# A change to a kernel

A Trainium2 kernel in Tile. Each change is traced through the code before it is run; then its result is given, and at the end why.

## The inputs

From the reference program:

~~~python
D_MODEL = 1024
BATCH = 1
SEQ = 256
DEPTH = 1
D_MIX = D_MODEL
HEAD_DIM = 64
NSA_HEADS = 8
NSA_KV_HEADS = 2
NSA_WIDTH = NSA_HEADS * HEAD_DIM
KV_W = NSA_KV_HEADS * HEAD_DIM
CONV_GROUPS = 8
CONV_WIDTH = D_MIX - NSA_WIDTH
CONV_K = 3
CMP_BLK = 32
CMP_STRIDE = 16
SEL_BLK = 64
SEL_TOPN = 8
WINDOW = 512
Q_BLK = 64
FORCE_SCORE = 1e4
REL_BUCKETS = 32
REL_MAX_DIST = 128
PEER_HEADS = 8
PEER_NKEYS = 128
PEER_EXPERTS = PEER_NKEYS * PEER_NKEYS
PEER_QDIM = 128
PEER_TOPK = 16
PEER_CHUNK = 128
EPS = 1e-6
IN_SIZES = (NSA_WIDTH, KV_W, KV_W, KV_W, KV_W, KV_W, KV_W, NSA_HEADS * 3,
            CONV_WIDTH, CONV_WIDTH, CONV_WIDTH)
IN_COLS = sum(IN_SIZES)
SPLIT_POINTS = tuple(int(v) for v in np.cumsum(IN_SIZES)[:-1])
kernel_name = 'hybrid_nsa_shortconv_peer'
_drawn_inputs = setup_inputs
def setup_inputs(seed: int = 0) -> dict:
    key = jax.random.key(seed)
    ks = jax.random.split(key, 24)
    L, D, dh = DEPTH, D_MODEL, HEAD_DIM
    def nrm(k, shape, s):
        return jax.random.normal(k, shape, jnp.float32) * s
    def gain(k, shape):
        return 1.0 + 0.05 * jax.random.normal(k, shape, jnp.float32)
    return {
        'x': nrm(ks[0], (BATCH, SEQ, D), 1.0),
        'c': nrm(ks[1], (BATCH, D), 1.0),
        'ln_mix_g': gain(ks[2], (L, D)),
        'ln_ffn_g': gain(ks[3], (L, D)),
        'w_mod': nrm(ks[4], (L, D, 6 * D), 0.5 * D ** -0.5),
        'b_mod': nrm(ks[5], (L, 6 * D), 0.02),
        'w_in': nrm(ks[6], (L, D, IN_COLS), D ** -0.5),
        'cmp_pe_k': nrm(ks[7], (L, CMP_BLK, dh), 0.1),
        'cmp_pe_v': nrm(ks[8], (L, CMP_BLK, dh), 0.1),
        'cmp_wk1': nrm(ks[9], (L, CMP_BLK * dh, dh), (CMP_BLK * dh) ** -0.5),
        'cmp_wk2': nrm(ks[10], (L, dh, dh), dh ** -0.5),
        'cmp_wv1': nrm(ks[11], (L, CMP_BLK * dh, dh), (CMP_BLK * dh) ** -0.5),
        'cmp_wv2': nrm(ks[12], (L, dh, dh), dh ** -0.5),
        'conv_w': nrm(ks[13], (L, CONV_K, 1, CONV_WIDTH), CONV_K ** -0.5),
        'norm_attn_g': gain(ks[14], (L, NSA_WIDTH)),
        'norm_conv_g': gain(ks[15], (L, CONV_WIDTH)),
        'w_out': nrm(ks[16], (L, D_MIX, D), D_MIX ** -0.5),
        'peer_wq': nrm(ks[17], (L, D, PEER_HEADS * PEER_QDIM), D ** -0.5),
        'peer_keys': nrm(ks[18], (L, PEER_HEADS, 2, PEER_NKEYS, PEER_QDIM // 2), (PEER_QDIM // 2) ** -0.5),
        'peer_u': nrm(ks[19], (L, PEER_EXPERTS, D), D ** -0.5),
        'peer_v': nrm(ks[20], (L, PEER_EXPERTS, D), PEER_HEADS ** -0.5),
        'rel_table': nrm(ks[21], (REL_BUCKETS, NSA_HEADS), 0.5),
        'ln_final_g': gain(ks[22], (D,)),
    }
def setup_inputs(seed=0):
    import zlib
    import numpy as np
    out = dict(_drawn_inputs(seed))
    spreads = {}
    factors = {'ln_ffn_g': 4.015,
     'cmp_pe_k': 8.0,
     'cmp_pe_v': 3.886,
     'norm_attn_g': 4.927,
     'norm_conv_g': 4.572}
    for name, (base, spread) in spreads.items():
        noise = np.random.default_rng([zlib.crc32(name.encode()), seed]).standard_normal(out[name].shape)
        drawn = base * np.exp(spread * noise) if base else spread * noise
        out[name] = __import__('jax').numpy.asarray(drawn.astype(out[name].dtype))
    for name, factor in factors.items():
        out[name] = (out[name] * factor).astype(out[name].dtype)
    return out
~~~

## The kernel

This version passes the check below. Parts that the changes do not touch are left out, as marked.

~~~python
import math
from contextlib import ExitStack
from itertools import chain, zip_longest
import numpy as np
import concourse.bass as bass
import concourse.tile as tile
from concourse import mybir
from concourse.masks import make_identity
F32 = mybir.dt.float32
F32R = mybir.dt.float32r
F16 = mybir.dt.float16
I32 = mybir.dt.int32
U32 = mybir.dt.uint32
AF = mybir.ActivationFunctionType
OP = mybir.AluOpType
AX = mybir.AxisListType.X
PSUM = bass.MemoryType.PSUM
DRAM = bass.MemoryType.DRAM
T = 256
D = 1024
KT_ = 8
H = 8
NE = 128
XA = 74
EPS = 1e-6
NEG = -1e30
FREE = 1.3
GSC = 2.0 ** 15
(V_C, V_G1, V_G2, V_SH1, V_SC1, V_SH2, V_SC2) = range(0, 56, 8)
V_GA, V_GC, V_CW = 56, 60, 64
NVEC = 76
def layer(nc, tc, d, dbg=None):
    V, S, G, E, Q = nc.vector, nc.scalar, nc.gpsimd, nc.tensor, nc.sync
    es = ExitStack()
    def pool(name, bufs=1, space=None, stack=es, side=None):
        kw = {"space": space} if space is not None else {}
        if side:
            kw["side"] = side
        return stack.enter_context(tc.tile_pool(name=name, bufs=bufs, **kw))
    def show(name, ap):
        if dbg and name in dbg:
# ... lines 42 to 47 stand in the diff
    def weights(src, n=D):
        raw = wst.tile([128, n], F32, name="wraw", bufs=4)
        Q.dma_start(raw, src)
        return raw
    def split(raw, name="w", p=wst, bufs=3):
        n = raw.shape[1]
        hi = p.tile([128, n], F32R, name=name + "hi", tag=name + "hi", bufs=bufs)
        lo = p.tile([128, n], F32R, name=name + "lo", bufs=bufs)
        if act_busy[0]:
            act_busy[0] -= 1
            V.tensor_copy(hi, raw)
        else:
            S.copy(hi, raw)
        V.tensor_sub(lo, raw, hi.bitcast(F32))
        return hi, lo
    win, wv = d["win"], d["wv"]
# ... lines 64 to 69 stand in the diff
    act_busy = [0]
    def ahead(n=3):
        while order and len(ready) < n:
            src, w = order.pop(0)
            ready.append(split(weights(src, w)))
    def next_weights():
        ahead()
        return ready.pop(0)
    hs = ExitStack()
    hp_ = pool("hT", stack=hs, side="right")
    fs = ExitStack()
    f = pool("front", stack=fs)
    aw = pool("awork", stack=fs)
# ... lines 83 to 88 stand in the diff
    oneh = f.tile([33, 384], F32, name="oneh")
    S.dma_start(oneh, d["oneh"])
    S.preload_act_table_set("natural_log_exp_and_others")
    ones = const.tile([128, 128], F32, name="ones")
    V.memset(ones, 1.0)
    ident = const.tile([128, 128], F32, name="ident")
    make_identity(nc, ident)
    def rstd_steps(out, sums, n, name, rest=None, p=None):
        w = sums.shape[1]
        t = (p or aw).tile([128, 4, w], F32, name=name, bufs=1)
        V.tensor_scalar(t[:, 0], sums, 1.0 / n, EPS if rest is None else rest, op0=OP.mult, op1=OP.add)
        S.activation(t[:, 1], t[:, 0], AF.Ln)
        S.activation(t[:, 2], t[:, 1], AF.Exp, scale=-0.5)
        yield
        if w == 1:
            V.scalar_tensor_tensor(t[:, 3], t[:, 2], t[:, 0], t[:, 2], op0=OP.mult, op1=OP.mult)
# ... lines 105 to 107 left out
        yield
        V.tensor_scalar(t[:, 3], t[:, 3], -0.5, 1.5, op0=OP.mult, op1=OP.add)
        yield
        V.tensor_mul(out, t[:, 2], t[:, 3])
        yield
    def rstd(*args):
        for _ in rstd_steps(*args):
            pass
    cact = const.tile([128, KT_], F32, name="cact")
    ct = f.tile([128, KT_], F32, name="ct")
    S.activation(ct, vec[:, V_C:V_C + 8], AF.Exp, scale=-1.0)
    V.tensor_scalar(ct, ct, 1.0, None, op0=OP.add)
    V.reciprocal(ct, ct)
# ... lines 121 to 141 stand in the diff
        for n in range(2):
            p = psp.tile([128, 512], F32, name=tag, bufs=2)
            mm(p, ones, acc[:, n * 512:(n + 1) * 512], True, True)
# ... lines 145 to 229 stand in the diff
        return p
    KT = f.tile([128, 528], F32, name="KT")
    vc = f.tile([64, 64], F32, name="vc")
    cw1 = [f.tile([128, 16, 64], F32, name="cw1%d" % s, tag="wohi", bufs=4) for s in range(2)]
    cw2 = f.tile([64, 2, 64], F32, name="cw2")
    Ys = []
    for s in range(2):
        Y = f.tile([128, 4, 144], F32, name="Y%d" % s)
        G.memset(Y, 0.0)
        p = project()
        Q.dma_start(Y[:, 2, 0:16], d["pe"][:, s])
        pv = p.rearrange("p (t a) -> p a t", a=2)
        for g in range(2):
            for a in range(2):
                S.copy(Y[a * 64:(a + 1) * 64, g, 0:128], pv[g * 64:(g + 1) * 64, a])
        Ys.append(Y)
        if s == 0:
            for i in range(2):
                Q.dma_start(cw1[i], d["cw1"][:, i])
            Q.dma_start(cw2, d["cw2"])
    def compress(s):
        hp = ps.tile([64, 4, 2, 16], F32, name="pt", bufs=1)
# ... lines 252 to 257 stand in the diff
        V.tensor_scalar(t[:, 0], z[:, 0:2, 0], z[:, 2, 0, 0:1], None, op0=OP.add)
# ... lines 259 to 272 stand in the diff
                mm(p[g * 64:(g + 1) * 64, 0:16], cw2[:, 0], hid[:, g, 0:16], True, True)
            S.copy(KT[:, 0:16], p[:, 0:16])
# ... lines 275 to 301 stand in the diff
                wh, wl = (w[:, kk * 280:(kk + 1) * 280] for w in (whi, wlo))
                mm(pv[a], hh, wh, k + kk == 0, False)
# ... lines 304 to 311 stand in the diff
    G.iota(rowi, pattern=[[0, 1]], base=0, channel_multiplier=1, allow_small_or_imprecise_dtypes=True)
    V.tensor_scalar(rowi, rowi, 31.0, None, op0=OP.is_ge)
    V.tensor_scalar(gate[:, 0, 0:24:3], gate[:, 0, 0:24:3], rowi, None, op0=OP.mult)
    mc = [f.tile([128, 4, T], F32R, name="mchi"), f.tile([128, 4, T], F32R, name="mclo")]
    sums = [f.tile([128, T], F32, name="sumc"), f.tile([128, T], F32, name="suma")]
    def square(i, c, src):
        if c == 0:
            S.activation(sums[i], src, AF.Square)
        else:
# ... lines 321 to 347 stand in the diff
            mm(p[:, a:a + 1], sums[i][:, a * 128:(a + 1) * 128], ones[:, 0:1], True, True)
# ... lines 349 to 481 stand in the diff
    i2T = gp.tile([128, T], F16, name="i2T")
    gT = [gp.tile([128, T], F16, name="gThi"), gp.tile([128, T], F16, name="gTlo")]
    iot = gp.tile([128, 128, 4], F16, name="iot")
    Ba = pool("Ba").tile([128, T // 4, XA, 4], F32, name="Ba")
    ps = pool("psg", space=PSUM)
    tk = ExitStack()
    k = pool("topk", stack=tk)
    kps = pool("pstk", space=PSUM, stack=tk)
    iof = k.tile([128, 128, 4], F32, name="iof")
    G.iota(iof, pattern=[[1, 128], [0, 4]], base=0, channel_multiplier=0, allow_small_or_imprecise_dtypes=True)
    V.tensor_copy(iot, iof)
# ... lines 493 to 499 stand in the diff
            p = [kps.tile([128, 2, 128], F32, name="pk", bufs=2) for s in range(2)]
            for a in range(2):
                for s in range(2):
                    half = slice(s * 64, (s + 1) * 64)
                    mm(p[s][:, a], q[half, a * 128:(a + 1) * 128], pk[half, h], True, True)
            for s in range(2):
                S.copy(sco[:, :, h, s], p[s])
        q = None
        for h in range(H):
            whi, wlo = next_weights()
            p = kps.tile([128, T], F32, name="pq", bufs=2)
            for kk in range(KT_):
                prod3(p, whi, wlo, kk, kk, kk == 0, kk == KT_ - 1)
# ... lines 513 to 515 left out
            S.copy(q, p)
            yield
        yield
        score(q, H - 1)
    def topk():
        v = k.tile([128, 16, 2, 16], F32, name="tv")
        ix = k.tile([128, 16, 2, 16], U32, name="tix")
        lo8, hi8 = slice(0, 8), slice(8, 16)
# ... lines 524 to 583 left out
        for th in range(16):
# ... lines 585 to 588 left out
            yield 1.10
            V.tensor_reduce(eid[:, th], e, axis=AX, op=OP.add)
            yield 1.80
# ... lines 592 to 594 left out
        for a in range(2):
            ts = slice(a * 128, (a + 1) * 128)
            p = kps.tile([128, 2, 128], F32, name="pk", bufs=2)
            E.transpose(p[:, 0], eid[:, a * 8:(a + 1) * 8].rearrange("p h j -> p (h j)"), ident)
            E.transpose(p[:, 1], w[:, a * 8:(a + 1) * 8].rearrange("p h j -> p (h j)"), ident)
            V.tensor_copy(ei[:, 0, ts], p[:, 0])
            ws = k.tile([128, 128], F32, name="ws", bufs=2)
            V.tensor_scalar(ws, p[:, 1], GSC, None, op0=OP.mult)
            V.tensor_copy(gT[0][:, ts], ws)
            V.tensor_sub(gT[1][:, ts], ws, gT[0][:, ts])
# ... lines 605 to 608 left out
        yield 0.90
    def gelu_tile(B, j):
        whi, wlo = next_weights()
        p = ps.tile([128, T], F32, name="ps", bufs=2)
        for kk in range(KT_):
            prod3(p, whi, wlo, kk, kk, kk == 0, kk == KT_ - 1)
# ... lines 615 to 621 stand in the diff
        mod_rows(acc, bias, bias, kps, "pq")
        V.tensor_scalar(bias, bias, 1.0 / GSC, None, op0=OP.mult)
        G.dma_start(gt2d, bias)
        yield 0.6
    gt2d = dram.tile([128, D], F32, name="gt2d")
    steps, gates = topk(), last_gate()
    for h, _ in enumerate(queries()):
        if h == H:
            gelu_tile(Ba, 0)
        if h > 1:
            next(steps)
            next(steps)
            next(steps)
    show("sco", sco)
    free = 0.0
    for i in range(1, XA):
        gelu_tile(Ba, i)
        free += FREE
        if i % 6 == 5:
            free -= next(gates, 0.0)
        while free > 0:
            free -= next(steps, 1.0)
    for _ in chain(steps, gates):
        pass
# ... lines 646 to 649 left out
    acc = [[ops.tile([128, 512], F32, name="acc%d%d" % (a, n)) for n in range(2)] for a in range(2)]
# ... lines 651 to 653 left out
    class Gate:
        def __init__(self, B, e0, n):
            self.B, self.e0, self.n = B, e0, n
            self.tb, self.hot, self.sums = 0, None, None
        def onehots(self):
# ... lines 659 to 661 left out
            ts, n, e0 = slice(self.tb * 8, self.tb * 8 + 8), self.n, self.e0
# ... lines 663 to 700 left out
    def split_acts(i):
# ... lines 702 to 704 left out
        src = B[:, :, j:j + 2, :].rearrange("p b e t -> p e b t")
# ... lines 706 to 713 left out
    def out_tile(i, acts, w, a, ns=(0, 1)):
        (ah, al), (vh, vl) = acts, w
        ts = slice(a * 128, (a + 1) * 128)
# ... lines 717 to 719 left out
    gate = Gate(Ba, 0, XA)
# ... lines 721 to 732 left out
    gate = Gate(Bb, XA, NE - XA)
    gate.onehots()
    for i in range(0, NE - 2, 2):
        gate.multiply()
        later = split_acts(i + 2)
# ... lines 738 to 749 left out
        if i == XA - 4:
# ... lines 751 to 755 left out
            lnf = fin.tile([128, D], F32, name="lnf")
            Q.dma_start(x1, x1d)
            Q.dma_start(g2, gt2d)
            row_bias(2, lnf)
            S.preload_act_table_set("natural_log_exp_and_others")
    w = [next_weights() for _ in range(3)]
    last = list(zip((NE - 3, NE - 2, NE - 1), (acts, later, later), w))
    for tiles, a, n in ((last[:2], 0, 0), (last[:2], 0, 1), (last[2:], 0, 0), (last[2:], 0, 1), (last, 1, 0), (last, 1, 1)):
        for i, t, wt in tiles:
            out_tile(i, t, wt, a, (n,))
    ms = fin.tile([128, 2, 8], F32, name="ms")
    y = fin.tile([128, 2, D], F32, name="y")
    def residual(a, n, c0=0, c1=512):
        cs = slice(n * 512 + c0, n * 512 + c1)
        t = fin.tile([128, c1 - c0], F32, name="ft%d" % c0)
        V.tensor_mul(t, acc[a][n][:, c0:c1], g2[:, cs])
        yield
        V.tensor_add(x1[:, a, cs], x1[:, a, cs], t)
        yield
    def squares(a, i, c0, c1, out):
        S.activation(out[:, :c1 - c0], x1[:, a, c0:c1], AF.Square, accum_out=ms[:, a, i:i + 1])
    def gather(a, i):
        V.tensor_scalar(ms[:, a, 4 + i:5 + i], ms[:, a, i:i + 1], 1.0 / D, ms[:, a, 3 + i:4 + i] if i else EPS,
                        op0=OP.mult, op1=OP.add)
    def norm(a, i):
# ... lines 781 to 789 stand in the diff
    run(residual(0, 1))
    squares(0, 1, 512, 1024, acc[0][1])
    G.tensor_mul(y[:, 0, 512:], x1[:, 0, 512:], lnf[:, 512:])
    gather(0, 0)
    res, nrm = residual(1, 0), norm(0, 1)
    next(res)
    next(nrm)
    next(res)
    squares(1, 0, 0, 512, acc[0][0])
    G.tensor_mul(y[:, 1, :512], x1[:, 1, :512], lnf[:, :512])
    ra, rb = residual(1, 1, 0, 256), residual(1, 1, 256, 512)
    next(nrm)
    next(ra)
    next(nrm)
    next(rb)
    next(nrm)
    next(ra)
    squares(1, 1, 512, 768, acc[0][1])
    gather(1, 0)
    next(rb)
    squares(1, 2, 768, 1024, acc[0][0])
    r0, r1 = ms[:, 0, 7:8], ms[:, 1, 7:8]
    V.tensor_scalar(y[:, 0, :512], y[:, 0, :512], r0, None, op0=OP.mult)
    store(0, Q, 0, 512)
# ... lines 814 to 837 left out
def _layout(x, c, ln_mix_g, ln_ffn_g, w_mod, b_mod, w_in, cmp_pe_k, cmp_pe_v, cmp_wk1, cmp_wk2, cmp_wv1, cmp_wv2,
# ... lines 839 to 848 left out
    vec = np.concatenate([col(np.asarray(c)[0]), col(ln_mix_g[0]), col(ln_ffn_g[0]), col(bm[0]), col(bm[1]),
# ... lines 850 to 855 left out
    wo = np.asarray(w_out)[0]
    wo = np.concatenate([wo[:512][perm], wo[512:]], axis=0).reshape(8, 128, 1024)
# ... lines 858 to 879 left out
~~~

## The check

Each version is built for the chip and then run in the instruction-level simulator with its race detector on. The run must end, and the outputs must be finite and agree with the reference within bounds. A version can fail by a data race, a semaphore race, a deadlock, NaN or inf, wrong values, a read of memory that it has not written, or a refusal by the build. The simulator fills memory that was never written with NaN and refuses most reads of bytes that still belong to an earlier tile. Tile gives a tile its slot at its first write; tiles of one tag take their slots in the order in which the code first writes them, while other ready work may be reordered; a deadlock over slots is found when the kernel is built.

## Change 1, to the kernel above

~~~diff
--- before.py
+++ after.py
@@ -42,6 +42,7 @@
             Q.dma_start(dbg[name], ap)
     def mm(out, lhsT, rhs, start, stop):
         E.matmul(out, lhsT, rhs, start=start, stop=stop)
+    es.enter_context(tc.manual_schedule())
     const = pool("const")
     dram = pool("dram", space=DRAM)
     wst = pool("wst")
@@ -64,6 +65,7 @@
     order = [(win[i], D) for i in (4, 5, 0, 1, 2, 3, 6, 7)]
     order += [(wv[:, k * 280:(k + 2) * 280], 560) for k in range(0, KT_, 2)]
     order += [(win[i + c], D) for c in range(4) for i in (16, 12, 8)]
+    order += [(d["w_out"][k], D) for k in range(3)]
     order += [(d["wq"][h], D) for h in range(H)] + [(d["ut"][i], D) for i in range(NE)]
     order += [(d["v"][i], D) for i in range(NE)]
     ready = []
@@ -83,6 +85,9 @@
     ps = pool("psf", space=PSUM, stack=fs)
     vec = const.tile([128, NVEC], F32, name="vec")
     S.dma_start(vec, d["vec"])
+    xn = f.tile([128, 2, D], F32, name="x")
+    for a in range(2):
+        Q.dma_start(xn[:, a], d["x"][a * 128:(a + 1) * 128])
     rel = f.tile([33, H], F32, name="rel")
     V.memset(rel, NEG)
     S.dma_start(rel[:32], d["rel"])
@@ -121,21 +126,21 @@
     V.tensor_mul(cact, vec[:, V_C:V_C + 8], ct)
     def mod_tile(j, k):
         return d["w_mod"][k * 128:(k + 1) * 128, j * D:(j + 1) * D]
-    def mod_steps(j, acc, eng, load):
-        for k in range(KT_):
-            w = load(mod_tile(j, k))
-            if k == 0:
-                S.activation(acc, w, AF.Copy, scale=cact[:, 0:1])
-            elif eng is V:
-                V.scalar_tensor_tensor(acc, w, cact[:, k:k + 1], acc, op0=OP.mult, op1=OP.add)
-            else:
-                S.activation(w, w, AF.Copy, scale=cact[:, k:k + 1])
-                eng.tensor_add(acc, acc, w)
-            yield 1.2
-    def mod_cols(p, acc):
-        for k in range(KT_):
-            E.matmul(p[:, k:k + 1], acc[:, k * 128:(k + 1) * 128], ones[:, 0:1], start=k == 0,
-                     stop=k == KT_ - 1, skip_group_check=True)
+    def gather_mod(acc, w, k):
+        if k == 0:
+            V.tensor_scalar(acc, w, cact[:, 0:1], None, op0=OP.mult)
+        else:
+            V.scalar_tensor_tensor(acc, w, cact[:, k:k + 1], acc, op0=OP.mult, op1=OP.add)
+    def mod_cols(acc, k0, k1):
+        p = ps.tile([128, k1 - k0], F32, name="pj", bufs=2)
+        for k in range(k0, k1):
+            E.matmul(p[:, k - k0:k - k0 + 1], acc[:, k * 128:(k + 1) * 128], ones[:, 0:1], start=k == k0,
+                     stop=k == k1 - 1, skip_group_check=True)
+        return p
+    def mod_vec(j, acc, vb):
+        o = const.tile([128, KT_], F32, name="mod%d" % j)
+        V.tensor_add(o, mod_cols(acc, 0, KT_), vec[:, vb:vb + KT_])
+        return o
     def row_bias(row, out, queue=Q):
         queue.dma_start(out, bass.AP(tensor=d["rows"].tensor, offset=d["rows"].offset + row * D, ap=[[0, 128], [1, D]]))
     def mod_rows(acc, out, bias, psp, tag):
@@ -145,85 +150,90 @@
             V.tensor_add(out[:, n * 512:(n + 1) * 512], p, bias[:, n * 512:(n + 1) * 512])
     def macc():
         return f.tile([128, D], F32, name="macc", bufs=4)
+    ms1 = f.tile([128, 2], F32, name="ms1")
+    r1 = f.tile([128, 2], F32, name="r1")
+    xs = [macc() for a in range(2)]
+    for a in range(2):
+        S.activation(xs[a], xn[:, a], AF.Square, accum_out=ms1[:, a:a + 1])
+    rstd(r1, ms1, D, "rs1")
+    xT = f.tile([128, KT_, T], F32, name="xT", tag="xT")
+    for a in range(2):
+        S.activation(xs[a], xn[:, a], AF.Copy, scale=r1[:, a:a + 1])
+    for k in range(0, KT_, 2):
+        pt = ps.tile([128, 2, T], F32, name="sc", bufs=2)
+        for kk in range(2):
+            for a in range(2):
+                E.transpose(pt[:, kk, a * 128:(a + 1) * 128], xs[a][:, (k + kk) * 128:(k + kk + 1) * 128], ident)
+        S.copy(xT[:, k:k + 2], pt)
     skew = dram.tile([128, 384], F32, name="skew")
     rels = f.tile([33, 16, H], F32, name="rels")
-    V.tensor_copy(rels, rel.unsqueeze(1).to_broadcast([33, 16, H]))
+    V.tensor_scalar(rels, rel.unsqueeze(1).to_broadcast([33, 16, H]), -1.0, None, op0=OP.mult)
     p = ps.tile([128, 384], F32, name="sc", bufs=2)
     mm(p, rels.rearrange("p r h -> p (r h)"), oneh, True, True)
     sk = f.tile([128, 384], F32, name="sk")
     S.copy(sk, p)
     S.dma_start(skew, sk)
     Wb = f.tile([128, H, T], F32, name="Wb")
-    xn = f.tile([128, 2, D], F32, name="x")
-    mod1 = []
-    for j, vb in ((0, V_SH1), (1, V_SC1)):
-        acc = macc()
-        for k in range(KT_):
-            w = weights(mod_tile(j, k))
-            if k == 0:
-                V.tensor_scalar(acc, w, cact[:, 0:1], None, op0=OP.mult)
-            else:
-                V.scalar_tensor_tensor(acc, w, cact[:, k:k + 1], acc, op0=OP.mult, op1=OP.add)
-            if j == 0 and k == 3:
-                Q.dma_start(xn, d["x"].rearrange("(a p) d -> p a d", p=128))
-        mod1.append((j, acc, vb))
-        if j == 0:
-            junk = aw.tile([128, D], F32, name="junk", tag="junk", bufs=1)
-            ms1 = f.tile([128, 2], F32, name="ms1")
-            r1 = f.tile([128, 2], F32, name="r1")
-            for a in range(2):
-                S.activation(junk, xn[:, a], AF.Square, accum_out=ms1[:, a:a + 1])
-            rstd(r1, ms1, D, "rs1")
-            xT = f.tile([128, KT_, T], F32, name="xT", tag="xT")
-            xs = [macc() for a in range(2)]
-            for a in range(2):
-                S.activation(xs[a], xn[:, a], AF.Copy, scale=r1[:, a:a + 1])
-            for k in range(0, KT_, 2):
-                pt = ps.tile([128, 2, T], F32, name="sc", bufs=2)
-                for kk in range(2):
-                    for a in range(2):
-                        E.transpose(pt[:, kk, a * 128:(a + 1) * 128],
-                                    xs[a][:, (k + kk) * 128:(k + kk + 1) * 128], ident)
-                S.copy(xT[:, k:k + 2], pt)
-    ahead(2)
-    def mod_vec(j, acc, vb):
-        p = ps.tile([128, KT_], F32, name="pj", bufs=2)
-        mod_cols(p, acc)
-        o = const.tile([128, KT_], F32, name="mod%d" % j)
-        V.tensor_add(o, p, vec[:, vb:vb + KT_])
-        return o
-    sh1, sc1 = [mod_vec(*m) for m in mod1]
+    acc = macc()
+    for k in range(KT_):
+        gather_mod(acc, weights(mod_tile(1, k)), k)
     A1 = const.tile([128, KT_], F32, name="A1")
-    V.scalar_tensor_tensor(A1, sc1, 1.0, vec[:, V_G1:V_G1 + 8], op0=OP.add, op1=OP.mult)
+    sh1 = const.tile([128, KT_], F32, name="sh1")
+    pA = mod_cols(acc, 0, KT_)
+    acc = macc()
+    for k in range(KT_ - 1):
+        gather_mod(acc, weights(mod_tile(0, k)), k)
+        if k == 4:
+            V.tensor_add(A1, pA, vec[:, V_SC1:V_SC1 + KT_])
+            V.scalar_tensor_tensor(A1, A1, 1.0, vec[:, V_G1:V_G1 + 8], op0=OP.add, op1=OP.mult)
+    w = weights(mod_tile(0, KT_ - 1))
+    for k0, k1 in ((0, 2), (2, KT_)):
+        cs = slice(k0 * 128, k1 * 128)
+        V.scalar_tensor_tensor(acc[:, cs], w[:, cs], cact[:, KT_ - 1:KT_], acc[:, cs], op0=OP.mult, op1=OP.add)
+    ahead(1)
     hT = [hp_.tile([128, KT_, T], F32R, name=n) for n in ("hhi", "hlo")]
-    def modulate(parts):
-        ts = []
-        for hi, lo, src, A, sh in parts:
-            t = aw.tile(list(src.shape), F32, name="ht", bufs=4)
-            V.tensor_scalar(t, src, A, sh, op0=OP.mult, op1=OP.add)
-            S.copy(hi, t)
-            ts.append(t)
-        for t, (hi, lo, *_) in zip(ts, parts):
-            V.tensor_sub(lo, t, hi.bitcast(F32))
-    for k in range(0, KT_, 2):
-        modulate([(hT[0][:, i], hT[1][:, i], xT[:, i], A1[:, i:i + 1], sh1[:, i:i + 1]) for i in (k, k + 1)])
+    for k0, k1 in ((0, 2), (2, KT_)):
+        V.tensor_add(sh1[:, k0:k1], mod_cols(acc, k0, k1), vec[:, V_SH1 + k0:V_SH1 + k1])
+        for k in range(k0, k1, 2):
+            t = aw.tile([128, 2, T], F32, name="ht", tag="pts", bufs=2)
+            for i in range(2):
+                S.activation(hT[0][:, k + i], xT[:, k + i], AF.Identity, scale=A1[:, k + i:k + i + 1],
+                             bias=sh1[:, k + i:k + i + 1])
+            V.tensor_scalar(t[:, 0], xT[:, k], A1[:, k:k + 1], sh1[:, k:k + 1], op0=OP.mult, op1=OP.add)
+            S.activation(t[:, 1], xT[:, k + 1], AF.Identity, scale=A1[:, k + 1:k + 2], bias=sh1[:, k + 1:k + 2])
+            for i in range(2):
+                V.tensor_sub(hT[1][:, k + i], t[:, i], hT[0][:, k + i].bitcast(F32))
     def prod3(out, whi, wlo, k_w, k_h, first, last, n=T, off=0):
         hh, hl = hT[0][:, k_h, off:off + n], hT[1][:, k_h, off:off + n]
         mm(out, whi[:, k_w * 128:(k_w + 1) * 128], hh, first, False)
         mm(out, whi[:, k_w * 128:(k_w + 1) * 128], hl, False, False)
         mm(out, wlo[:, k_w * 128:(k_w + 1) * 128], hh, False, last)
-    def side_load(src):
-        w = f.tile([128, D], F32, name="mraw", bufs=2)
-        Q.dma_start(w, src)
-        return w
     accs = {j: macc() for j in (2, 3, 4)}
     def side_mods():
-        for j in (2, 3, 4):
-            yield from mod_steps(j, accs[j], G, side_load)
+        tiles = [(j, k) for j in (2, 3, 4) for k in range(KT_)]
+        def load(n):
+            if n == len(tiles):
+                return None
+            w = f.tile([128, D], F32, name="mraw", bufs=2)
+            Q.dma_start(w, mod_tile(*tiles[n]))
+            return w
+        w = load(0)
+        yield
+        for n, (j, k) in enumerate(tiles):
+            later = load(n + 1)
+            cs = cact[:, k:k + 1]
+            o = w if k else accs[j]
+            if n % 2:
+                G.tensor_tensor(o, w, cs.to_broadcast([128, D]), op=OP.mult)
+            else:
+                S.activation(o, w, AF.Copy, scale=cs)
+            if k:
+                G.tensor_add(accs[j], accs[j], w)
+            w = later
+            yield
     side = side_mods()
     def project():
         whi, wlo = next_weights()
-        next(side, None)
         p = ps.tile([128, T], F32, name="pj", bufs=2)
         for k in range(KT_):
             prod3(p, whi, wlo, k, k, k == 0, k == KT_ - 1)
@@ -252,6 +262,7 @@
         for j in range(16):
             ya = Ys[s][:, :, j:j + 128].rearrange("p g (n e) -> p g n e", e=8)[:, :, :, 0]
             mm(hp, cw1[s][:, j, :], ya.unsqueeze(2).to_broadcast([128, 4, 2, 16]), j == 0, j == 15)
+        yield
         z = aw.tile([64, 4, 2, 16], F32, name="cz", bufs=2)
         S.copy(z[:, 0:3], hp[:, 0:3])
         t = aw.tile([64, 5, 2, 16], F32, name="cg", bufs=2)
@@ -259,14 +270,14 @@
         V.tensor_mul(t[:, 1], t[:, 0], t[:, 0])
         V.tensor_scalar(t[:, 1], t[:, 1], 0.044715, 1.0, op0=OP.mult, op1=OP.add)
         V.tensor_mul(t[:, 1], t[:, 1], t[:, 0])
+        yield
         S.activation(t[:, 2], t[:, 1], AF.Exp, scale=-2.0 * math.sqrt(2.0 / math.pi))
         V.tensor_scalar(t[:, 2], t[:, 2], 1.0, None, op0=OP.add)
         V.reciprocal(t[:, 3], t[:, 2])
         hid = f.tile([64, 2, 32], F32, name="hid%d" % s)
         G.memset(hid, 0.0)
         V.tensor_mul(hid[:, :, 0:15], t[:, 0, :, 0:15], t[:, 3, :, 0:15])
-        return hid
-    def compress_out(s, hid):
+        yield
         p = ps.tile([128, 128], F32, name="pt", bufs=1)
         if s == 0:
             for g in range(2):
@@ -275,27 +286,112 @@
         else:
             mm(p[0:64, 0:64], hid, cw2[:, 1], True, True)
             S.copy(vc, p[0:64, 0:64])
+        yield
     qT = f.tile([128, 4, T], F32, name="qT")
     def query(c):
-        S.activation(qT[:, c], project(), AF.Copy, scale=0.125)
-    query(0)
-    hid0 = compress(0)
-    query(1)
-    hid1 = compress(1)
-    query(2)
-    for i in range(0, 128, 16):
-        G.dma_start(Wb[i:i + 16], bass.AP(tensor=skew.tensor, offset=skew.offset + 127 - i,
-                                          ap=[[384 * H - 1, 16], [384, H], [1, T]]))
-    compress_out(0, hid0)
-    query(3)
-    compress_out(1, hid1)
-    S.copy(KT[:, 16:272], project())
-    S.copy(KT[:, 272:528], project())
+        p = project()
+        yield
+        S.activation(qT[:, c], p, AF.Copy, scale=-0.125)
+        yield
+    def keys(i):
+        p = project()
+        yield
+        S.copy(KT[:, i:i + T], p)
+        yield
+    def run(*gens):
+        for _ in zip_longest(*gens):
+            pass
+    com = [compress(s) for s in range(2)]
+    next(side)
+    for i, steps in enumerate((query(0), query(1), query(2), query(3), keys(16), keys(272))):
+        next(steps)
+        if i < 4:
+            next(com[0])
+        if i == 1:
+            for j in range(0, 128, 16):
+                Q.dma_start(Wb[j:j + 16], bass.AP(tensor=skew.tensor, offset=skew.offset + 127 - j,
+                                                  ap=[[384 * H - 1, 16], [384, H], [1, T]]))
+        next(steps)
+        if i >= 3:
+            next(com[1])
+            next(side)
+    Pc = [f.tile([128, 2, 32], F32, name="Pc%d" % i) for i in range(2)]
+    for t in Pc:
+        G.memset(t, 0.0)
+    gate = f.tile([128, 2, 24], F32, name="gate")
     vg = f.tile([128, 2, 256], F32, name="vg")
-    gate = f.tile([128, 2, 24], F32, name="gate")
+    class Unit:
+        def __init__(self, c, qt):
+            self.c, self.qt = c, qt
+            self.nk, self.ncm = 128 * (qt + 1), 15 if qt else 7
+            self.heads, self.PT = [], []
+        def scores(self, g):
+            c, nk = self.c, self.nk
+            gs = slice(g * 64, (g + 1) * 64)
+            sc = ps.tile([128, 2, 512], F32, name="sc", bufs=2)
+            qa = qT[gs, c, self.qt * 128:(self.qt + 1) * 128]
+            mm(sc[:, 0, 0:16 + nk], qa, KT[gs, 0:16 + nk], True, True)
+            mm(sc[:, 1, 16:16 + nk], qa, KT[gs, 272:272 + nk], True, True)
+            Sb = aw.tile([128, 2, T], F32, name="Sb", bufs=3)
+            Sc = aw.tile([128, 16], F32, name="Sc", bufs=4)
+            m = aw.tile([128, 3, 3], F32, name="sm", bufs=4)
+            self.heads.append((sc, Sb, Sc, m))
+        def exps(self, g):
+            nk, ncm, h = self.nk, self.ncm, g * 4 + self.c
+            sc, Sb, Sc, m = self.heads[g]
+            k0 = 31 if self.qt else 159
+            for b in range(2):
+                V.tensor_tensor_reduce(Sb[:, b, :nk], sc[:, b, 16:16 + nk], Wb[:, h, T - nk:], 1.0, -NEG,
+                                       OP.add, OP.min, m[:, 0, b + 1:b + 2])
+            V.tensor_tensor_reduce(Sc[:, :ncm], sc[:, 0, :ncm], Wb[:, h, k0:k0 + 16 * (ncm - 1) + 1:16], 1.0, -NEG,
+                                   OP.add, OP.min, m[:, 0, 0:1])
+            for b in range(2):
+                S.activation(Sb[:, b, :nk], Sb[:, b, :nk], AF.Exp, scale=-1.0, bias=m[:, 0, b + 1:b + 2],
+                             accum_out=m[:, 1, b + 1:b + 2])
+            S.activation(Sc[:, :ncm], Sc[:, :ncm], AF.Exp, scale=-1.0, bias=m[:, 0, 0:1], accum_out=m[:, 1, 0:1])
+        def weigh(self):
+            nk, ncm = self.nk, self.ncm
+            for g in range(2):
+                h = g * 4 + self.c
+                sc, Sb, Sc, m = self.heads[g]
+                V.reciprocal(m[:, 2], m[:, 1])
+                V.tensor_mul(m[:, 2], m[:, 2], gate[:, self.qt, h * 3:h * 3 + 3])
+                V.tensor_scalar(Pc[self.qt][:, g, :ncm], Sc[:, :ncm], m[:, 2, 0:1], None, op0=OP.mult)
+                for b in range(2):
+                    V.tensor_scalar(Sb[:, b, :nk], Sb[:, b, :nk], m[:, 2, b + 1:b + 2], None, op0=OP.mult)
+        def turn(self, g):
+            qt, Sb = self.qt, self.heads[g][1]
+            pt = ps.tile([128, 2, qt + 1, 128], F32, name="pt", bufs=1)
+            for b in range(2):
+                for kt in range(qt + 1):
+                    E.transpose(pt[:, b, kt], Sb[:, b, kt * 128:(kt + 1) * 128], ident)
+            pts = aw.tile([128, 2, qt + 1, 128], F32, name="pts", bufs=2)
+            S.copy(pts, pt)
+            self.PT.append(pts)
+        def turn_compressed(self):
+            pct = ps.tile([64, 128], F32, name="pt", bufs=1)
+            E.transpose(pct, Pc[self.qt].rearrange("p g n -> p (g n)"), ident)
+            self.pcs = aw.tile([64, 128], F32, name="pcs", bufs=2)
+            S.copy(self.pcs, pct)
+        def values(self, oT):
+            qt, ncm = self.qt, self.ncm
+            for g in range(2):
+                o = oT[g * 64:(g + 1) * 64, qt * 128:(qt + 1) * 128]
+                mm(o, vc[g * 32:g * 32 + ncm], self.pcs[g * 32:g * 32 + ncm], True, False)
+                for b in range(2):
+                    for kt in range(qt + 1):
+                        mm(o, vg[:, kt, b * 128 + g * 64:b * 128 + (g + 1) * 64], self.PT[g][:, b, kt], False,
+                           b == 1 and kt == qt)
+    units = [Unit(c, qt) for c in range(4) for qt in range(2)]
+    for g in range(2):
+        units[0].scores(g)
+    for g in range(2):
+        units[0].exps(g)
     pv = [ps.tile([128, 280], F32, name="pj", bufs=2) for a in range(2)]
     for k in range(0, KT_, 2):
         whi, wlo = next_weights()
+        if k == 4:
+            next(com[1])
         for kk in range(2):
             for a in range(2):
                 hh, hl = (hT[i][:, k + kk, a * 128:(a + 1) * 128] for i in range(2))
@@ -304,8 +400,8 @@
                 mm(pv[a], hh, wl, False, False)
                 mm(pv[a], hl, wh, False, k + kk == KT_ - 1)
     for a in range(2):
+        S.activation(gate[:, a], pv[a][:, 256:280], AF.Exp, scale=-1.0)
         S.copy(vg[:, a], pv[a][:, :256])
-        S.activation(gate[:, a], pv[a][:, 256:280], AF.Exp, scale=-1.0)
     V.tensor_scalar(gate, gate, 1.0, None, op0=OP.add)
     V.reciprocal(gate, gate)
     rowi = f.tile([128, 1], F32, name="rowi")
@@ -321,27 +417,6 @@
             t = aw.tile([128, T], F32, name="sq", bufs=2)
             S.activation(t, src, AF.Square)
             G.tensor_add(sums[i], sums[i], t)
-    def conv():
-        for c in range(4):
-            chs = aw.tile([128, T], F32, name="chs", bufs=2)
-            S.copy(chs, project())
-            yield
-            z = aw.tile([128, 2 + T], F32, name="cvz", bufs=2)
-            G.memset(z[:, 0:2], 0.0)
-            V.tensor_mul(z[:, 2:], project(), chs)
-            y = aw.tile([128, T], F32, name="cvy", bufs=2)
-            cw = lambda i: vec[:, V_CW + i * 4 + c:V_CW + i * 4 + c + 1]
-            V.tensor_scalar(y, z[:, 2:], cw(2), None, op0=OP.mult)
-            V.scalar_tensor_tensor(y, z[:, 1:1 + T], cw(1), y, op0=OP.mult, op1=OP.add)
-            V.scalar_tensor_tensor(y, z[:, 0:T], cw(0), y, op0=OP.mult, op1=OP.add)
-            yield
-            oc = aw.tile([128, T], F32, name="oc", bufs=1)
-            V.tensor_mul(oc, project(), y)
-            square(0, c, oc)
-            gc = vec[:, V_GC + c:V_GC + c + 1]
-            S.activation(mc[0][:, c], oc, AF.Copy, scale=gc)
-            V.scalar_tensor_tensor(mc[1][:, c], oc, gc, mc[0][:, c].bitcast(F32), op0=OP.mult, op1=OP.subtract)
-            yield
     def group_rstd(i, name):
         p = ps.tile([128, 2], F32, name="pj", bufs=2)
         for a in range(2):
@@ -349,133 +424,171 @@
         r = f.tile([128, 2], F32, name=name)
         rstd(r, p, 512, name + "t")
         return r
-    Pc = [f.tile([128, 2, 32], F32, name="Pc%d" % i) for i in range(2)]
-    for t in Pc:
-        G.memset(t, 0.0)
-    def attend(c, qt, oT):
-        nk = 128 * (qt + 1)
-        ncm = 15 if qt else 7
-        pc = Pc[qt]
-        PT = []
-        for g in range(2):
-            h = g * 4 + c
-            gs = slice(g * 64, (g + 1) * 64)
-            sc = ps.tile([128, 2, 512], F32, name="sc", bufs=2)
-            qa = qT[gs, c, qt * 128:(qt + 1) * 128]
-            mm(sc[:, 0, 0:16 + nk], qa, KT[gs, 0:16 + nk], True, True)
-            mm(sc[:, 1, 16:16 + nk], qa, KT[gs, 272:272 + nk], True, True)
-            Sb = aw.tile([128, 2, T], F32, name="Sb", bufs=3)
-            Sc = aw.tile([128, 16], F32, name="Sc", bufs=3)
-            V.tensor_tensor(Sb[:, :, :nk], sc[:, :, 16:16 + nk],
-                            Wb[:, h, T - nk:].unsqueeze(1).to_broadcast([128, 2, nk]), op=OP.add)
-            k0 = 31 if qt else 159
-            V.tensor_tensor(Sc[:, :ncm], sc[:, 0, :ncm], Wb[:, h, k0:k0 + 16 * (ncm - 1) + 1:16], op=OP.add)
-            m = aw.tile([128, 3, 3], F32, name="sm", bufs=3)
-            V.tensor_reduce(m[:, 0, 1:3], Sb[:, :, :nk], axis=AX, op=OP.max, negate=True)
-            V.tensor_reduce(m[:, 0, 0:1], Sc[:, :ncm], axis=AX, op=OP.max, negate=True)
-            for b in range(2):
-                S.activation(Sb[:, b, :nk], Sb[:, b, :nk], AF.Exp, bias=m[:, 0, b + 1:b + 2],
-                             accum_out=m[:, 1, b + 1:b + 2])
-            S.activation(Sc[:, :ncm], Sc[:, :ncm], AF.Exp, bias=m[:, 0, 0:1], accum_out=m[:, 1, 0:1])
-            V.reciprocal(m[:, 2], m[:, 1])
-            V.tensor_mul(m[:, 2], m[:, 2], gate[:, qt, h * 3:h * 3 + 3])
-            V.tensor_scalar(pc[:, g, :ncm], Sc[:, :ncm], m[:, 2, 0:1], None, op0=OP.mult)
-            for b in range(2):
-                V.tensor_scalar(Sb[:, b, :nk], Sb[:, b, :nk], m[:, 2, b + 1:b + 2], None, op0=OP.mult)
-            pt = ps.tile([128, 2, qt + 1, 128], F32, name="pt", bufs=1)
-            for b in range(2):
-                for kt in range(qt + 1):
-                    E.transpose(pt[:, b, kt], Sb[:, b, kt * 128:(kt + 1) * 128], ident)
-            pts = aw.tile([128, 2, qt + 1, 128], F32, name="pts", bufs=3)
-            S.copy(pts, pt)
-            PT.append(pts)
-        pct = ps.tile([64, 128], F32, name="pt", bufs=1)
-        E.transpose(pct, pc.rearrange("p g n -> p (g n)"), ident)
-        pcs = aw.tile([64, 128], F32, name="pcs", bufs=2)
-        S.copy(pcs, pct)
-        for g in range(2):
-            gs = slice(g * 64, (g + 1) * 64)
-            o = oT[gs, qt * 128:(qt + 1) * 128]
-            mm(o, vc[g * 32:g * 32 + ncm], pcs[g * 32:g * 32 + ncm], True, False)
-            for b in range(2):
-                for kt in range(qt + 1):
-                    mm(o, vg[:, kt, b * 128 + g * 64:b * 128 + (g + 1) * 64], PT[g][:, b, kt], False,
-                       b == 1 and kt == qt)
+    def out_weights(k):
+        return split(weights(d["w_out"][k]), "wo", f, 4)
+    def out_products(m, w, a, c0, c1):
+        p = ps.tile([128, c1 - c0], F32, name="pj", bufs=2)
+        ts = slice(a * 128, (a + 1) * 128)
+        for k in range(4):
+            mm(p, m[0][:, k, ts], w[k][0][:, c0:c1], k == 0, False)
+            mm(p, m[0][:, k, ts], w[k][1][:, c0:c1], False, False)
+            mm(p, m[1][:, k, ts], w[k][0][:, c0:c1], False, k == 3)
+        return p
+    gt1 = f.tile([128, D], F32, name="gt1")
+    def add_out(p, r, a, c0, c1):
+        t = aw.tile([128, c1 - c0], F32, name="cot", bufs=2)
+        V.scalar_tensor_tensor(t, p, r[:, a:a + 1], gt1[:, c0:c1], op0=OP.mult, op1=OP.mult)
+        V.tensor_add(xn[:, a, c0:c1], xn[:, a, c0:c1], t)
+    nside = [1]
+    def more_side(n):
+        while nside[0] < n:
+            next(side, None)
+            nside[0] += 1
+    def conv():
+        bias = aw.tile([128, D], F32, name="mbias", tag="junk", bufs=1)
+        row_bias(0, bias)
+        w = []
+        for c in range(4):
+            p = project()
+            yield
+            chs = aw.tile([128, T], F32, name="chs", bufs=2)
+            S.copy(chs, p)
+            if c > 1:
+                w.append(out_weights(2 + 2 * (c - 2) + 2))
+            yield
+            p = project()
+            yield
+            z = aw.tile([128, 2 + T], F32, name="cvz", bufs=2)
+            G.memset(z[:, 0:2], 0.0)
+            V.tensor_mul(z[:, 2:], p, chs)
+            y = aw.tile([128, T], F32, name="cvy", bufs=2)
+            cw = lambda i: vec[:, V_CW + i * 4 + c:V_CW + i * 4 + c + 1]
+            V.tensor_scalar(y, z[:, 2:], cw(2), None, op0=OP.mult)
+            V.scalar_tensor_tensor(y, z[:, 1:1 + T], cw(1), y, op0=OP.mult, op1=OP.add)
+            V.scalar_tensor_tensor(y, z[:, 0:T], cw(0), y, op0=OP.mult, op1=OP.add)
+            if c > 1:
+                w.append(out_weights(2 + 2 * (c - 2) + 3))
+            yield
+            p = project()
+            yield
+            oc = aw.tile([128, T], F32, name="oc", bufs=1)
+            V.tensor_mul(oc, p, y)
+            square(0, c, oc)
+            gc = vec[:, V_GC + c:V_GC + c + 1]
+            S.activation(mc[0][:, c], oc, AF.Copy, scale=gc)
+            V.scalar_tensor_tensor(mc[1][:, c], oc, gc, mc[0][:, c].bitcast(F32), op0=OP.mult, op1=OP.subtract)
+            if c == 3:
+                more_side(10)
+                mod_rows(accs[2], gt1, bias, ps, "pj")
+                rc = group_rstd(0, "rc")
+            yield
+        for a in range(2):
+            for n in range(2):
+                p = out_products(mc, w, a, n * 512, n * 512 + 512)
+                yield
+                add_out(p, rc, a, n * 512, n * 512 + 512)
+                yield
     mah = f.tile([128, 2, 4, T], F32R, name="mah", tag="xT")
     ma = [mah[:, 0], mah[:, 1]]
-    gt1 = f.tile([128, D], F32, name="gt1")
-    ms2 = f.tile([128, 2, 2], F32, name="ms2")
-    r2 = f.tile([128, 2], F32, name="r2")
-    def out_proj(m, k0, evac):
-        w = [split(weights(d["w_out"][k0 + k]), "wo", f, 4) for k in range(4)]
-        for a in range(2):
-            for n in range(2):
-                ns = slice(n * 512, (n + 1) * 512)
-                ts = slice(a * 128, (a + 1) * 128)
-                p = ps.tile([128, 512], F32, name="pj", bufs=2)
-                for k in range(4):
-                    mm(p, m[0][:, k, ts], w[k][0][:, ns], k == 0, False)
-                    mm(p, m[0][:, k, ts], w[k][1][:, ns], False, False)
-                    mm(p, m[1][:, k, ts], w[k][0][:, ns], False, k == 3)
-                evac(p, a, n, ns)
-                yield
-    def add_out(p, r, a, ns):
-        t = aw.tile([128, 512], F32, name="cot", bufs=2)
-        V.scalar_tensor_tensor(t, p, r[:, a:a + 1], gt1[:, ns], op0=OP.mult, op1=OP.mult)
-        V.tensor_add(xn[:, a, ns], xn[:, a, ns], t)
-    def conv_out(p, a, n, ns):
-        add_out(p, rc, a, ns)
-    def attn_out(p, a, n, ns):
-        add_out(p, ra, a, ns)
-        j2 = aw.tile([128, 512], F32, name="j2", tag="junk", bufs=1)
-        S.activation(j2, xn[:, a, ns], AF.Square, accum_out=ms2[:, a, n:n + 1])
-        if n == 0:
-            V.tensor_scalar(ms2[:, a, 0:1], ms2[:, a, 0:1], 1.0 / D, EPS, op0=OP.mult, op1=OP.add)
-            return
-        rstd(r2[:, a:a + 1], ms2[:, a, 1:2], D, "rs2%d" % a, ms2[:, a, 0:1])
+    fill = conv()
+    for u, unit in enumerate(units):
+        c, qt = unit.c, unit.qt
+        if qt == 0:
+            oT = ps.tile([128, T], F32, name="oT", bufs=1)
+        if u == 0:
+            next(fill)
+            unit.weigh()
+            next(fill)
+        after = units[u + 1] if u + 1 < len(units) else None
+        for g in range(2):
+            unit.turn(g)
+            if after:
+                after.scores(g)
+        unit.turn_compressed()
+        if after:
+            for g in range(2):
+                after.exps(g)
+        next(fill, None)
+        if after:
+            after.weigh()
+        more_side(nside[0] + 2)
+        next(fill, None)
+        unit.values(oT)
+        if qt:
+            square(1, c, oT)
+            ga = vec[:, V_GA + c:V_GA + c + 1]
+            S.activation(ma[0][:, c], oT, AF.Copy, scale=ga)
+            V.scalar_tensor_tensor(ma[1][:, c], oT, ga, ma[0][:, c].bitcast(F32), op0=OP.mult, op1=OP.subtract)
+        next(fill, None)
+        more_side(nside[0] + 1)
+        next(fill, None)
+    for _ in fill:
+        pass
+    more_side(25)
+    w = [next_weights() for _ in range(3)] + [out_weights(3)]
+    sh2 = mod_vec(3, accs[3], V_SH2)
+    A2 = mod_vec(4, accs[4], V_SC2)
+    V.scalar_tensor_tensor(A2, A2, 1.0, vec[:, V_G2:V_G2 + 8], op0=OP.add, op1=OP.mult)
+    ra = group_rstd(1, "ra")
+    ms2 = f.tile([128, 2, 8], F32, name="ms2")
+    def attn_out(p, a, i, c0, c1):
+        add_out(p, ra, a, c0, c1)
+        j = aw.tile([128, 512], F32, name="j2", tag="junk", bufs=1)
+        S.activation(j[:, :c1 - c0], xn[:, a, c0:c1], AF.Square, accum_out=ms2[:, a, i:i + 1])
+    def gather_squares(a, i):
+        V.tensor_scalar(ms2[:, a, 4 + i:5 + i], ms2[:, a, i:i + 1], 1.0 / D, ms2[:, a, 3 + i:4 + i] if i else EPS,
+                        op0=OP.mult, op1=OP.add)
+    def diagonal(a, i):
+        rstd(ms2[:, a, 7:8], ms2[:, a, i:i + 1], D, "rs2%d" % a, ms2[:, a, 3 + i:4 + i])
         dg = aw.tile([128, 128], F32, name="dg", bufs=2)
-        V.tensor_scalar(dg, ident, r2[:, a:a + 1], None, op0=OP.mult)
+        V.tensor_scalar(dg, ident, ms2[:, a, 7:8], None, op0=OP.mult)
+        return dg
+    def norm_turned(a, dg):
+        out = []
         for k in range(0, KT_, 4):
             p = ps.tile([128, 4, 128], F32, name="sc", bufs=2)
             for kk in range(4):
                 mm(p[:, kk], xn[:, a, (k + kk) * 128:(k + kk + 1) * 128], dg, True, True)
-            ts = slice(a * 128, (a + 1) * 128)
-            modulate([(hT[0][:, i, ts], hT[1][:, i, ts], p[:, i - k], A2[:, i:i + 1], sh2[:, i:i + 1])
-                      for i in range(k, k + 4)])
-    mah = f.tile([128, 2, 4, T], F32R, name="mah", tag="xT")
-    ma = [mah[:, 0], mah[:, 1]]
-    fill = conv()
-    def attention(c, nfill):
-        oT = ps.tile([128, T], F32, name="oT", bufs=1)
-        for qt in range(2):
-            attend(c, qt, oT)
-            for _ in range(nfill):
-                next(fill, None)
-        square(1, c, oT)
-        ga = vec[:, V_GA + c:V_GA + c + 1]
-        S.activation(ma[0][:, c], oT, AF.Copy, scale=ga)
-        V.scalar_tensor_tensor(ma[1][:, c], oT, ga, ma[0][:, c].bitcast(F32), op0=OP.mult, op1=OP.subtract)
-    for c in range(3):
-        attention(c, 2)
-    for _ in side:
-        pass
-    bias = aw.tile([128, D], F32, name="mbias", tag="junk", bufs=1)
-    row_bias(0, bias)
-    mod_rows(accs[2], gt1, bias, ps, "pj")
-    rc = group_rstd(0, "rc")
-    fill = out_proj(mc, 4, conv_out)
-    attention(3, 2)
-    sh2, sc2 = mod_vec(3, accs[3], V_SH2), mod_vec(4, accs[4], V_SC2)
-    A2 = const.tile([128, KT_], F32, name="A2")
-    V.scalar_tensor_tensor(A2, sc2, 1.0, vec[:, V_G2:V_G2 + 8], op0=OP.add, op1=OP.mult)
-    ra = group_rstd(1, "ra")
-    for _ in out_proj(ma, 0, attn_out):
-        pass
+            out.append(p)
+        return out
+    def modulate2(a, pts):
+        ts = slice(a * 128, (a + 1) * 128)
+        t = aw.tile([128, KT_, 128], F32, name="ht2", bufs=1)
+        for k in range(4):
+            V.tensor_scalar(t[:, k], pts[0][:, k], A2[:, k:k + 1], sh2[:, k:k + 1], op0=OP.mult, op1=OP.add)
+            S.copy(hT[0][:, k, ts], t[:, k])
+            V.tensor_sub(hT[1][:, k, ts], t[:, k], hT[0][:, k, ts].bitcast(F32))
+            yield
+        for k in range(4, 8):
+            S.activation(t[:, k], pts[1][:, k - 4], AF.Identity, scale=A2[:, k:k + 1], bias=sh2[:, k:k + 1])
+            S.copy(hT[0][:, k, ts], t[:, k])
+            V.tensor_sub(hT[1][:, k, ts], t[:, k], hT[0][:, k, ts].bitcast(F32))
+            yield
+    p0 = out_products(ma, w, 0, 0, 512)
+    p1 = out_products(ma, w, 0, 512, 1024)
+    attn_out(p0, 0, 0, 0, 512)
+    gather_squares(0, 0)
+    p2 = out_products(ma, w, 1, 0, 512)
+    attn_out(p1, 0, 1, 512, 1024)
+    dg = diagonal(0, 1)
+    p3 = out_products(ma, w, 1, 512, 768)
+    attn_out(p2, 1, 0, 0, 512)
+    gather_squares(1, 0)
+    pts = norm_turned(0, dg)
+    p4 = out_products(ma, w, 1, 768, 1024)
+    attn_out(p3, 1, 1, 512, 768)
+    gather_squares(1, 1)
+    mod = modulate2(0, pts)
+    for _ in range(4):
+        next(mod)
+    attn_out(p4, 1, 2, 768, 1024)
+    dg = diagonal(1, 2)
+    run(mod)
+    run(modulate2(1, norm_turned(1, dg)))
     x1d = dram.tile([128, 2, D], F32, name="x1d")
     G.dma_start(x1d, xn)
     show("x1", xn)
     fs.close()
-    es.enter_context(tc.manual_schedule())
     sl = ExitStack()
     gp = pool("gidx")
     i1T = gp.tile([128, T], F16, name="i1T")
@@ -493,7 +606,7 @@
     io50 = k.tile([128, 50], F32, name="io50")
     G.iota(io50, pattern=[[1, 50]], base=0, channel_multiplier=0, allow_small_or_imprecise_dtypes=True)
     pk = k.tile([128, H, 128], F32, name="pk")
-    Q.dma_start(pk, d["pk"])
+    G.dma_start(pk, d["pk"])
     sco = k.tile([128, 2, H, 2, 128], F32, name="sco")
     def queries():
         def score(q, h):
@@ -615,7 +728,9 @@
         S.activation(B[:, :, j, :], p.rearrange("p (b t) -> p b t", t=4), AF.Gelu_apprx_tanh)
     def last_gate():
         acc = k.tile([128, D], F32, name="gacc")
-        yield from mod_steps(5, acc, V, weights)
+        for j in range(KT_):
+            gather_mod(acc, weights(mod_tile(5, j)), j)
+            yield 1.2
         bias = k.tile([128, D], F32, name="gbias")
         row_bias(1, bias, G)
         yield 0.0
@@ -781,9 +896,6 @@
         return rstd_steps(ms[:, a, 7:8], ms[:, a, i:i + 1], D, "rs3%d" % a, ms[:, a, 3 + i:4 + i], fin)
     def store(a, eng, c0, c1):
         eng.dma_start(d["out"][a * 128:(a + 1) * 128, c0:c1], y[:, a, c0:c1])
-    def run(*gens):
-        for _ in zip_longest(*gens):
-            pass
     run(residual(0, 0))
     squares(0, 0, 0, 512, acc[0][0])
     G.tensor_mul(y[:, 0, :512], x1[:, 0, :512], lnf[:, :512])
~~~

### Trace

1. Hunks in order.
 - `es.enter_context(tc.manual_schedule())` moves from after `fs.close()` to the top, so the whole front is issued in written order.
 - `order` gains three `w_out` tiles between the conv weights and `wq`.
 - `xn` is loaded earlier, in two DMAs.
 - `mod_steps` becomes `gather_mod`. `mod_cols` now allocates a `pj` tile.
 - The norm of x moves up, with `xs` taken from `macc`. `rels` is negated.
 - `ht` takes tag `pts`. `side_mods` is rewritten over `mraw` (2 slots).
 - `compress`, `query` and `keys` become generators.
 - `attend` becomes class `Unit` using `tensor_tensor_reduce`.
 - `conv` absorbs the conv half of the output projection.
 - The attention half is written out flat, with `w = [next_weights() for _ in range(3)] + [out_weights(3)]`.
 - `pk` is loaded from the Pool queue, `last_gate` uses `gather_mod`, and the later `run` is removed.

2. PSUM in the front. `sc` at `[128, 2, 512]` takes 2 banks × 2 slots = 4. `pj` takes 2, `pt` 1 and `oT` 1, which makes 8 of 8. The new `mod_cols` tile, the `out_products` tiles (at most 512 columns) and `norm_turned`'s `[128, 4, 128]` each fit one bank per slot. Space closes.

3. `macc`, 4 slots. First writes run `xs[0]`, `xs[1]`, acc for j=1, acc for j=0, then `accs[2]`, `accs[3]`, `accs[4]`. The last three reuse the slots of `xs[0]`, `xs[1]` and acc(1). The readers of `xs` are the transposes; the readers of acc(1) are the matmuls behind `pA`. All are written earlier, so a strict order can meet them.

4. `pj`, 2 slots, early part. `pA` is read at `k == 4` of the next loop, before the two `mod_cols` calls for sh1. Each of those is read by its `V.tensor_add` at once. No slot is held past its turn.

5. `compress` and `pt` (one slot). `com[0]` steps at i=0..3: matmuls into hp, copy to z, exp, output. `com[1]` starts at i=3, after `com[0]`'s fourth step in the same trip, steps again at i=4 and 5, and finishes at `k == 4` of the wv loop. `vc` is therefore written before `unit.values`. The first `turn` comes later still. Closed.

6. Does the sign change hold? `qT` is scaled by -0.125 and `Wb` is negated, so the sum is -s. The reduction `OP.min` gives -max s, and `Exp` with `scale=-1.0` and that bias gives exp(s - max). The mask value becomes +1e30, which min passes over wherever a row has an unmasked key. This is consistent, and `tensor_tensor_reduce` has only one PSUM input, so the one-PSUM-input rule for VectorE is kept.

7. `Unit` slots. `after.scores(g)` writes `sc` once unit u's `exps` have read it. `after.exps` writes `Sb` (3 slots) after both `turn` calls have read unit u's. For u=0: unit 0 holds slots 0 and 1, and unit 1 takes 2 and 0, with slot 0's transposes already written. `pts` (2 slots) is read by `values` before the next unit's `turn`. `oT` is read by `square` and the two `ma` lines at qt=1, before the next c. Closed.

8. `wohi`, 4 slots: the two `cw1` tiles, then w_out rows 4, 5, 6, 7, then row 3. Rows 6 and 7 reuse the `cw1` slots, read by `compress` long before. Row 3 reuses row 4's slot, whose matmuls lie in `conv`, all written before row 3's split. Closed.

9. `whi`/`wlo` have 3 slots in `split`. Can the look-ahead overrun them? `ahead` runs `while order and len(ready) < n` with n=3, and `next_weights` calls it before each pop. In `project` this gives 3 ready, pop 1, its matmuls written, and only then a fourth split. Three slots suffice exactly.

10. Now the new line `w = [next_weights() for _ in range(3)]`. The projections consumed before it are 2 + 4 + 2 from `win`, 4 from `wv` and 12 in `conv`, so the next entries are w_out 0, 1, 2, then wq 0, 1, and so on. After the last project, `ready` holds w_out 0 and 1.
 - Call 1: `ahead` splits w_out[2]; pops w_out[0]. The three slots hold w_out 0, 1, 2.
 - Call 2: `ready` has 2 and `order` is not empty, so `ahead` splits wq[0]; pops w_out[1].
 - Call 3: `ahead` splits wq[1]; pops w_out[2].
 Five tiles are asked of three slots. wq[0] needs w_out[0]'s slot and wq[1] needs w_out[1]'s.

11. Who releases w_out[0]? Its readers are the matmuls in `out_products(ma, w, ...)` for p0 to p4, all written later. `act_busy[0]` is 0, so the wq[0] split is `S.copy(hi, raw)` on ScalarE, followed by `V.tensor_sub(lo, ...)`, which reads hi. ScalarE's queue is strict FIFO, as the Trainium skill's PSUM page states, and under the manual schedule the written order is the issue order.

12. Could TensorE finish those matmuls first? p0 needs `w[3]`, which is `out_weights(3)`; its `S.copy` and `V.tensor_sub` are written after the blocked copy. Also p2 needs a `pj` slot, freed by `attn_out(p0)` on VectorE, behind the blocked `V.tensor_sub`. So ScalarE waits for TensorE and TensorE waits for ScalarE: a cycle. The final `w = [next_weights() for _ in range(3)]` at the kernel's end differs because `order` has run out there and nothing is split ahead.

13. Was this reorderable before? The old `out_proj` used `split(..., "wo", f, 4)` for all four rows, and that region was scheduled freely. The change moves three rows into the `w` tag and fixes the order at once.

14. Remaining places. `mraw`: `load(n + 1)` takes the slot of tile n-1, whose Pool add is already written. `mah` under tag `xT` is first written after xT's last readers. `run` is now defined earlier in the same function, so its later calls resolve. `gather_mod` in `last_gate` keeps `weights` from `wraw`. `manual_schedule` itself was already in use for the second half.

15. Weighing: the one fault found is the slot cycle of steps 10 to 12. It holds on every issue order the manual schedule allows and should be found when the kernel is built, before any value is computed. The forecast is a deadlock over the `whi`/`wlo` slots.

Verdict before the run: it deadlocks (chance of passing: 7 in 100).

### Result

The version deadlocked.

~~~text
DeadlockException: Deadlock detected!
Tile pj_1888 (needed by I-1889, InstMatmult from kernel.py::44) is waiting for a slot of tag 'pj' (without tag= or offset=, a tile's tag is its name) of pool 'psf' (bufs=2); all of that tag's slots are held by pj_1866, pj_1877.
Tile whi_1849 (needed by I-1851, InstTensorCopy from kernel.py::61) is waiting for a slot of tag 'whi' (without tag= or offset=, a tile's tag is its name) of pool 'wst' (bufs=3); all of that tag's slots are held by whi_1498, whi_1588, whi_1843.
Tile wraw_2150 (needed by I-2151, InstDMACopy from kernel.py::51) is waiting for a slot of tag 'wraw' (without tag= or offset=, a tile's tag is its name) of pool 'wst' (bufs=4); all of that tag's slots are held by wraw_1847, wraw_1853, wraw_1859, wraw_2117.
If the tiles on a line above must be live at the same time, raise bufs= for their tag or give some of them another tag.
  line 988, in kernel: with tile.TileContext(nc) as tc:
~~~

## Trying a fix

Steps 10 to 12 found it: whi_1849 is wq[0], held out by w_out 0 to 2 (whi_1498, whi_1588, whi_1843). TensorE stops before p0, at pj_1888 in group_rstd(1, "ra"), because pj_1866 and pj_1877 await mod_vec additions. The repair must take three tiles without splitting wq.

~~~diff
--- before.py
+++ after.py
@@ -526,5 +526,6 @@
         pass
     more_side(25)
-    w = [next_weights() for _ in range(3)] + [out_weights(3)]
+    ahead()
+    w = [ready.pop(0) for _ in range(3)] + [out_weights(3)]
     sh2 = mod_vec(3, accs[3], V_SH2)
     A2 = mod_vec(4, accs[4], V_SC2)
~~~

One ahead() splits only w_out[2], so the three pops fill exactly three slots and leave ready empty. The first wq split then comes from queries(), after every matmul of p0 to p4 is written. The wo, pj and sc counts still close. The remaining risk is a fault that the deadlock hid: values from the negated scores, a race, or an operand rule in the new front. A pass is likely. Chance of passing: 86 in 100.

The patched version passed the check.

The pass confirms that the cycle is gone and that no second fault showed under the check; the patched version was not run on a chip. The patch cures the fault for the check. It gives up splitting wq 0 and 1 before the attention products. "The repair must take three tiles without splitting wq" is too strong: the message also offers raising `bufs=`, which no run tested. No other printed place needs the same mend.

## Why change 1 failed

The deciding rule, from the message and the code, is that a tag's slot returns only after its tile's last access, here its last reader. Under `tc.manual_schedule()` that reader may not depend, through its operands, its slots or an engine's queue, on the split that waits for the slot.

Before the change, `out_proj` split all four rows under "wo", with four slots apart from the look-ahead's `whi`/`wlo`, and no look-ahead into wq came between them and their matmuls. That region was also scheduled freely.

On a chip. The build stops while the instructions are being ordered, so no program exists and nothing reaches a chip.

The trace in hindsight. Steps 10 and 11 decided it: five tiles on three slots, with the readers written later. Step 12 reaches the right cycle but places TensorE's stop too late. Its p0 and p2 dependencies are true, but the queue stops earlier, at `group_rstd`.

Step 14's "whose Pool add is already written" is false for k = 0 tiles: no add reads them, only the scaling into `accs[j]`, so the slot argument still holds. Step 12's remark that `order` has run out at the kernel's final `w` is loose: with the printed helpers the first of those three calls can still split the last `v` tile, but that tile is one of the three popped, and nothing is split beyond them. In the patched version the other places that the trace closed raised no fault under the check.

To carry over. When a look-ahead helper fetches several tiles that must stay live together under a manual schedule, run its refill by hand to the last call and count the popped tiles that are still live, together with those it splits beyond them, against the tag's `bufs`. If the count is larger, the build deadlocks when the readers that would free a slot depend, through data, slots or an engine's queue, on the split that waits for it.
